# A change to a kernel

A Trainium2 kernel in raw Bass. Each change is traced through the code before it is run; then its result is given, and at the end why.

## The inputs

From the reference program:

~~~python
D_MODEL = 1024
BATCH = 1
SEQ = 1024
DEPTH = 1
CHUNK = 64
Q_BLOCK = 128
EPS = 1e-6
MIX_WIDTH = D_MODEL
SB_HEAD_DIM = 64
SB_HEADS = (MIX_WIDTH // 2) // SB_HEAD_DIM
SB_WIDTH = SB_HEADS * SB_HEAD_DIM
MLA_V = 64
MLA_HEADS = (MIX_WIDTH - SB_WIDTH) // MLA_V
MLA_WIDTH = MLA_HEADS * MLA_V
MLA_NOPE = 64
MLA_ROPE = 32
MLA_Q_RANK = 384
MLA_KV_RANK = 256
ROPE_THETA = 10000.0
IN_SPLITS = (SB_WIDTH, SB_WIDTH, SB_WIDTH, MLA_Q_RANK, MLA_KV_RANK, MLA_ROPE)
IN_WIDTH = sum(IN_SPLITS)
MEM_TOKENS = 256
MEM_HEADS = 4
MEM_HEAD_DIM = D_MODEL // MEM_HEADS
N_GROUPS = 4
EXPERTS_PER_GROUP = 4
N_EXPERTS = N_GROUPS * EXPERTS_PER_GROUP
EXPERT_TOP_K = 2
EXPERT_FF = 512
kernel_name = "hybrid_stickbreak_mla_mem_hmoe_layer"
~~~

The reference program's inputs, by name, type and shape:

~~~text
x: float32 [1, 1024, 1024]
mem: float32 [1, 256, 1024]
positions: int32 [1, 1024]
norm_mix_g: float32 [1024]
w_in: float32 [1024, 2208]
mla_q_norm_g: float32 [384]
w_uq: float32 [384, 768]
mla_kv_norm_g: float32 [256]
w_ukv: float32 [256, 1024]
mla_qn_g: float32 [64]
mla_qr_g: float32 [32]
mla_kn_g: float32 [64]
mla_kr_g: float32 [32]
sb_out_g: float32 [512]
mla_out_g: float32 [512]
w_o: float32 [1024, 1024]
norm_mem_g: float32 [1024]
mem_src_g: float32 [1024]
w_mq: float32 [1024, 1024]
w_mkv: float32 [1024, 2048]
mem_qhead_g: float32 [256]
mem_khead_g: float32 [256]
w_mo: float32 [1024, 1024]
norm_moe_g: float32 [1024]
w_group: float32 [1024, 4]
b_group: float32 [4]
w_router: float32 [1024, 16]
b_router: float32 [16]
w_gate: float32 [16, 1024, 512]
w_up: float32 [16, 1024, 512]
w_down: float32 [16, 512, 1024]
~~~

## The kernel

This version passes the check below. Parts that the changes do not touch are left out, as marked.

~~~python
import math
import numpy as np
import concourse.bass as bass
from concourse import mybir
from contextlib import ExitStack
F32 = mybir.dt.float32
F32R = mybir.dt.float32r
BF16 = mybir.dt.bfloat16
I32 = mybir.dt.int32
ACT = mybir.ActivationFunctionType
ALU = mybir.AluOpType
AX = mybir.AxisListType
P = 128
SEQ, DM, MEM = 1024, 1024, 256
T, DC, MT = SEQ // P, DM // P, MEM // P
EPS = 1e-6
HEADS, HD = 8, 64
PAIRS = HEADS // 2
# ... lines 19 to 22 left out
SBW = HEADS * HD
# ... lines 24 to 26 left out
MH, MHD = 4, 256
NG, EG = 4, 4
NE, FF = NG * EG, 512
FC = FF // P
GRP = 4
# ... lines 32 to 35 left out
TAB = SLOTS + 2
PARTS = 4
BIG = 64.0
class Steps:
    def __init__(self, eng, own):
        self.eng, self.own, self.counts, self.last = eng, own, {}, None
    def __call__(self, ins, sem=None):
        sem = self.own if sem is None else sem
        self.counts[sem.name] = self.counts.get(sem.name, 0) + 1
        ins.then_inc(sem, 1)
        self.last = (sem, self.counts[sem.name])
    def settle(self):
        self.eng.wait_ge(*self.last)
def blocks(kind, u):
    return GRP * (UNITS[kind][u][1] + 1)
GROUPS = (("w_v", 2 * SBW, SBW), ("w_q", 0, SBW), ("w_k", SBW, SBW), ("w_cq", MLA0, QR), ("w_ckv", MLA0 + QR, KVR + ROPE),
# ... lines 52 to 58 left out
ORDER = [*range(T)]
FIRST = {"sb": 1, "mla": 0}
def row(kind, n):
    u, k = divmod(n, ROWS)
    first = 1 if kind == "sb" or u < PAIRS else 0
    return u, (k // 2 + first) % GRP, k % 2
ROW_STEPS = {("sb", 8): {-1: (0, 1), 0: (2,), 2: (3,), 3: (4,), 4: (5,), 5: (6,), 6: (7,)},
# ... lines 66 to 68 left out
             ("mla", "last short"): {j: (2 * j, 2 * j + 1) for j in range(4)}}
SCORE_STEPS = {("sb", 8): {0: (2, 3), 3: (4, 5), 5: (6, 7)},
# ... lines 71 to 73 left out
               ("mla", "last short"): {j: (2 * j + 2, 2 * j + 3) for j in range(3)}}
def plan(table, kind, u):
    return table[kind, "last short" if kind == "mla" and u == PAIRS - 1 else blocks(kind, u)]
# ... lines 77 to 82 left out
def transposition_rounds():
    rounds = []
    def add(kind, key, engine, n=2):
        for half in range(n):
            rounds.append(((kind, key, half), engine))
# ... lines 88 to 113 left out
    for j in range(T):
        if j == T - 1:
            add("hT", 0, "dve")
        add("stats", j, "dve", 1)
    for j in range(T - 1):
        add("mqT", j, "act")
        add("hT", j + 1, "dve")
        if j >= 1:
# ... lines 122 to 129 stand in the diff
        add("router", j, "dve", 1)
    add("rank", 0, "dve", 1)
    return rounds
def moe_layer(nc, x, mem, positions, norm_mix_g, w_in, mla_q_norm_g, w_uq, mla_kv_norm_g, w_ukv,
              mla_qn_g, mla_qr_g, mla_kn_g, mla_kr_g, sb_out_g, mla_out_g, w_o, norm_mem_g,
              mem_src_g, w_mq, w_mkv, mem_qhead_g, mem_khead_g, w_mo, norm_moe_g, w_group, b_group,
              w_router, b_router, w_gate, w_up, w_down, out, debug=None):
    ROUNDS = transposition_rounds()
    ROUND = {key: i for i, (key, _) in enumerate(ROUNDS)}
    LAST = {(kind, u): ROUND[kind, u, blocks(kind, u) - 1, 1] for kind in ("sb", "mla") for u in range(N_UNITS)}
    EMPTIED = []
    seen = {"act": 0, "dve": 0}
    for _, engine in ROUNDS:
        seen[engine] += 1
        EMPTIED.append((engine, seen[engine]))
# ... lines 145 to 150 left out
    with ctx:
        def sem(name):
            return ctx.enter_context(nc.semaphore(name))
        def small(name, shape, dt=F32):
            return ctx.enter_context(nc.sbuf_tensor(name, shape, dt))
        ARENA = 50720
        arena = small("arena", [P, ARENA])
        base = nc.sbuf_base - 4 * ARENA
        def over(name, dt, at, *dims):
            assert at + math.prod(dims) <= ARENA
            return nc.alloc_sbuf_tensor_at(name, [P, *dims], dt, offset=base + 4 * at)
        psum = ctx.enter_context(nc.psum_tensor("psum", [P, 8, 512], F32))
        def cut(at, *dims):
            n = math.prod(dims)
            assert at + n <= ARENA
            v = arena[:, at:at + n]
# ... lines 167 to 179 left out
        for g, (name, _, n) in enumerate(GROUPS):
            at = 24576 if g % 2 else 16384
            w_raw.append(cut(at, DC, n))
            w_split.append((over(name + "_high", F32R, at + DC * n, DC, n), over(name + "_rest", F32R, at, DC, n)))
# ... lines 184 to 200 left out
        def row_buffers(kind, first, second):
            bufs = {}
            for b, at in ((0, first), (1, second)):
                for r in range(GRP):
                    n = P * (GRP + r + 1)
                    if b == 0 or not last_row(kind, r):
                        for a in range(2):
                            bufs[r, a, b] = cut(at, n)
                            at += n
# ... lines 210 to 224 left out
        p_short, at = {}, 44288
        for b in range(2):
            for r in range(GRP):
                for a in range(2):
                    if b == 0 and r in (0, 3):
                        p_short[r, a, b] = cut(39424 + (P * GRP if r == 0 else 0) * 2 + P * (r + 1) * a, P * (r + 1))
                    else:
                        p_short[r, a, b] = cut(at, P * (r + 1))
                        at += P * (r + 1)
# ... lines 234 to 239 left out
        wmq_split = (over("w_mq_high", F32R, 32768, DC, DM), over("w_mq_rest", F32R, 24576, DC, DM))
        mvo_raw = over("mvo_raw", F32, 0, DC, DM)
        mvo_split = (over("mvo_high", F32R, 16384, DC, DM), over("mvo_rest", F32R, 0, DC, DM))
# ... lines 243 to 246 left out
        h1T = (over("h1T_high", F32R, 40960, DC, P), over("h1T_rest", F32R, 41984, DC, P))
        h1T_first = (h1T[0], over("h1T_rest_of_tile_0", F32R, 43008, DC, P))
        mq_sb = cut(43008, DM)
        mqT = cut(44032, DC, P)
        mp = cut(45056, MH, MEM)
        mpT = (over("mem_probs_high", F32R, 45056, DC, P), over("mem_probs_rest", F32R, 46080, DC, P))
        tn = mq_sb
        tT = mqT
# ... lines 255 to 266 left out
        mp_last = cut(40960, MH, MEM)
        eq, og, sel, sel2, o1, o2, o12 = (cut(40960 + T * EG * i, T, EG) for i in range(7))
        by_group = cut(41184, T * EG, NG)
# ... lines 270 to 280 left out
        ident = small("ident", [P, P])
        before = small("before", [P, P])
# ... lines 283 to 285 left out
        rtmp = small("rtmp", [P, 5, P])
        mix_sum = rtmp[:, 0:2, :]
        lane = rtmp[:, 2, :]
        slot_no = rtmp[:, 3, 0:TAB]
# ... lines 290 to 301 left out
        kr_all = rtmp[:, 3:5, :].rearrange("p a (b c) -> p (a b) c", c=ROPE)
# ... lines 303 to 317 left out
        m4 = small("m4", [P, MH])
        v4 = small("v4", [P, MH])
        sc = small("sc", [P, MH])
        mmx = small("mmx", [P, MH])
        mnb = small("mnb", [P, MH])
        mrs = small("mrs", [P, MH])
        mri = small("mri", [P, MH])
# ... lines 325 to 331 stand in the diff
        extra = cut(48768, NE)
        ends_0 = cut(48784, NE + 1)
        ends = ends_0[:, 1:NE + 1]
        s4 = cut(48896, 3, T, EG)
        tie4 = small("tie4", [P, EG])
        slotf = small("slotf", [P, SLOTS])
# ... lines 338 to 371 left out
        s_t = sem("transposition_bank_full")
        s_te = {"act": sem("transposition_bank_emptied_by_act"), "dve": sem("transposition_bank_emptied_by_dve")}
# ... lines 374 to 377 left out
        s_wmo = [sem(f"w_mo_loaded{h}") for h in range(MH)]
# ... lines 379 to 407 left out
        s_wql = sem("w_mq_rest_ready")
        s_mvo = [sem(f"mvo_reloaded{i}") for i in range(4)]
        s_mvh = sem("mvo_high_ready")
        s_mvl = sem("mvo_rest_ready")
# ... lines 412 to 417 left out
        s_om = sem("mix_product")
        s_h1 = sem("half_of_mix_added")
        s_h1q = sem("h1_mean_square")
        s_hth1 = sem("h1T_high_ready")
        s_mph = sem("mem_probs_high_ready")
        s_msc = sem("mem_scores_full")
# ... lines 424 to 429 stand in the diff
        s_mop = sem("mem_output_product")
        s_h2 = sem("h2_ready")
        s_h2q = sem("h2_mean_square")
        s_tn = sem("moe_input_ready")
        s_tnd = sem("moe_input_stored")
        s_wr = sem("router_loaded")
# ... lines 436 to 473 left out
        s_act = sem("act_own")
# ... lines 475 to 478 left out
        def bank(i):
            return psum[:, i, :]
# ... lines 481 to 487 left out
        def pair(i):
            return psum[:, 2 * i:2 * i + 2, :].rearrange("p a b -> p (a b)")
        def out_pair(n):
            return pair((2, 1, 3)[n % 3])
        def mix_of(a, j):
            return mix_split[a][:, j % 2, :, :] if j else mix_first[a][:, :, :]
        def scores_of(kind, n):
            if kind == "mla" and n < ROWS * PAIRS:
                return bank(2 + n % 4)
            return pair(1 + n % 2)
        @block.sync
        def _(sp):
            def rows(t):
                return slice(t * P, (t + 1) * P)
            def load_tile(n):
                if n >= XIN:
                    sp.wait_ge(s_t, ROUND[("x", n - XIN, 1)] + 1)
# ... lines 505 to 518 left out
            first = chunks(w_in, GROUPS[0][1], GROUPS[0][1] + SBW)
            for i in range(4):
                sp.dma_start(w_raw[0][:, 2 * i:2 * i + 2, :], first[:, 2 * i:2 * i + 2, :]).then_inc(s_w0[i], 16)
# ... lines 522 to 526 left out
            with nc.allow_non_contiguous_dma(reason="small gain vectors laid along the partitions"):
# ... lines 528 to 541 left out
                sp.dma_start(wr[:, :, 0:NG], w_group.rearrange("(c p) e -> p c e", p=P)).then_inc(s_wr, 16)
                sp.dma_start(wr[:, :, NG:NG + NE], w_router.rearrange("(c p) e -> p c e", p=P)).then_inc(s_wr, 16)
                sp.dma_start(br[:, 0:NG], b_group.partition_broadcast(P)).then_inc(s_wr, 16)
                sp.dma_start(br[:, NG:NG + NE], b_router.partition_broadcast(P)).then_inc(s_wr, 16)
# ... lines 546 to 564 left out
            sp.wait_ge(s_te["act"], EMPTIED[ROUND[("mk", 1, 1)]][1])
# ... lines 566 to 595 left out
            for i in range(4):
                sp.dma_start(mvo_raw[:, 2 * i:2 * i + 2, :],
                             mvo_dram[:, 2 * DM * i:2 * DM * (i + 1)].rearrange("p (a b) -> p a b", a=2)).then_inc(s_mvo[i], 16)
            for j in range(T):
                if j == T - 2:
                    sp.wait_ge(s_mq, T)
# ... lines 602 to 620 left out
            last = sp.snap(n_slots - 1)
# ... lines 622 to 632 left out
        def _(pool):
# ... lines 634 to 667 left out
            whole = rtmp[:, 4, :].bitcast(I32)
# ... lines 669 to 708 left out
        def _(act):
# ... lines 710 to 713 left out
            def empty(key, dst, src):
                i = ROUND[key]
                act.wait_ge(s_t, i + 1)
                do(act.activation(dst, src, ACT.Copy), s_te["act"])
# ... lines 718 to 730 left out
            def input_high(key, dst):
                for half in range(2):
                    i = ROUND[(*key, half)]
                    act.wait_ge(s_t, i + 1)
# ... lines 735 to 761 left out
            def down_turned(kind, i):
                j = ROUND[(kind, i, 0)]
                act.wait_ge(s_t, j + 1)
                first, n = (0, 3) if kind == "cq" else (3, 2)
# ... lines 766 to 853 left out
            def mem_key_turned(m):
                for half in range(2):
                    j = ROUND[("mk", m, half)]
                    act.wait_ge(s_t, j + 1)
# ... lines 858 to 883 left out
            def attention(kind, bufs, s_done, one):
# ... lines 885 to 894 left out
                for u in range(N_UNITS):
# ... lines 896 to 902 left out
                    for j in range(-1, blocks(kind, u)):
# ... lines 904 to 910 left out
                        if kind == "mla" and u >= PAIRS and j in (2, 5):
# ... lines 912 to 914 left out
                            do(act.activation(wo_split[0][:, c, :], wo_raw[:, c, :], ACT.Copy, scale=gmix[:, c:c + 1]), s_woh)
# ... lines 916 to 918 left out
            def up_turned(kind, i):
                for half in range(2):
                    j = ROUND[(kind, i, half)]
                    act.wait_ge(s_t, j + 1)
                    do(act.activation((mkT_h if kind == "kf" else mqT_h)[0:QK, 4 * half:4 * half + 4, i * P:(i + 1) * P],
                                      bank(j % 2)[0:QK, :].rearrange("p (a b) -> p a b", a=4), ACT.Copy,
                                      scale=gk96[0:QK, 0:1] if kind == "kf" else 1.0), s_te["act"])
            for i in range(T):
                if i < T:
# ... lines 928 to 932 left out
                    if i >= 3:
                        act.wait_ge(s_t, ROUND[("kf", i - 3, 1)] + 1)
                    for half in range(2):
                        hs = slice(4 * half, 4 * half + 4)
                        kv = bank(6 + half).rearrange("p (a b) -> p a b", a=4)
                        do(act.activation(sq_k[:, i % 2, hs, :], kv[:, :, 0:NOPE], ACT.Square, scale=rkv))
                        do(act.activation(kf[:, hs, 0:NOPE], kv[:, :, 0:NOPE], ACT.Copy, scale=rkv))
                        do(act.activation(v_mla[:, i, 4 * half * HD:(4 * half + 4) * HD].rearrange("p (a b) -> p a b", a=4),
                                          kv[:, :, NOPE:NOPE + HD], ACT.Copy, scale=rkv), s_q3 if half else None)
                if i >= 2:
                    up_turned("kf", i - 2)
                if i < T:
                    act.wait_ge(s_p3, 2 * i + 2)
                    if i >= 3:
                        act.wait_ge(s_t, ROUND[("qf", i - 3, 1)] + 1)
                    for half in range(2):
                        hs = slice(4 * half, 4 * half + 4)
                        src = bank(4 + half)[:, 0:4 * QK].rearrange("p (a b) -> p a b", a=4)
                        do(act.activation(sq_q[:, i % 2, hs, :], src, ACT.Square, scale=rq))
                        do(act.activation(qf[:, hs, :], src, ACT.Copy, scale=rq), s_q3 if half else None)
                if i >= 2:
                    up_turned("qf", i - 2)
            def exps(n):
# ... lines 956 to 959 left out
                if before_ >= 0:
                    act.wait_ge(s_t, LAST["mla", before_] + 1)
# ... lines 962 to 965 left out
            def tile_of(j):
                return slice(ORDER[j] * P, (ORDER[j] + 1) * P)
            def mix_high_and_square(j):
                do(act.activation(mix_of(0, j), mixT[:, :, tile_of(j)], ACT.Copy), s_mxh)
# ... lines 970 to 973 left out
            def wide(key2, dst, sem_=None):
                for half in range(2):
                    i = ROUND[(*key2, half)]
                    act.wait_ge(s_t, i + 1)
                    do(act.activation(dst[:, 4 * half:4 * half + 4, :].rearrange("p a b -> p (a b)"), bank(i % 2), ACT.Copy),
                       sem_ if sem_ is not None else s_te["act"])
            def mean_square_of(j, to, sem_):
                do(act.activation(junk_b[:, 0:DM].rearrange("p (a b) -> p a b", a=DC), mixT[:, :, tile_of(j)],
                                  ACT.Square, scale=DM ** -0.5, accum_out=to), sem_)
                do.settle()
            def high(s, part, used, steps=range(PARTS)):
# ... lines 985 to 988 left out
                for c in steps:
                    k = slice(n * c, n * c + n)
                    act.activation(split[part][0][:, k, :], stage[part][:, k, :], ACT.Copy).then_inc(s_hi[part], 1)
            act.wait_ge(s_t, LAST["mla", N_UNITS - 1] + 1)
            act.wait_ge(s_pos, 32)
            for j in range(T):
# ... lines 995 to 1001 left out
                if j >= 2:
                    act.wait_ge(s_h1, 2 * (j - 1))
                    mean_square_of(j - 2, mst[:, j - 2:j - 1], s_h1q)
                act.wait_ge(s_wmq[j], 16)
                do(act.activation(wmq_split[0][:, j, :], wmq_raw[:, j, :], ACT.Copy, scale=ghq[:, j:j + 1]), s_wqh)
            wide(("hT", 0), h1T[0], s_hth1)
# ... lines 1008 to 1026 stand in the diff
                    do(act.activation(dst[:, h, :], pair(2)[:, MEM * h:MEM * (h + 1)], ACT.Exp, scale=sc[:, h:h + 1],
                                      bias=mnb[:, h:h + 1], accum_out=mrs[:, h:h + 1]), s_me)
            for j in range(T - 1):
                if j >= 2:
                    act.wait_ge(s_t, ROUND[("router", j - 2, 0)] + 1)
                wide(("mqT", j), mqT)
                wide(("hT", j + 1), h1T[0], s_hth1)
# ... lines 1034 to 1044 stand in the diff
            act.wait_ge(s_mop, T - 1)
            wide(("pT", T - 1), mpT[0], s_mph)
            act.wait_ge(s_h2, T - 1)
            mean_square_of(T - 2, m2[:, 0:1], s_h2q)
            wide(("tT", T - 2), tT)
            high(0, 0, None)
            def last_squares(half):
# ... lines 1052 to 1057 left out
            act.wait_ge(s_t, ROUND[("router", T - 2, 0)] + 1)
            last_squares(1)
            wide(("tT", T - 1), tT)
            act.wait_ge(s_rt, 1)
            act.wait_ge(s_hg, 2)
            do(act.activation(tn, tn, ACT.Copy, scale=rt2[:, 0:1]), s_tn)
# ... lines 1064 to 1066 left out
            def rows_high(s):
                for half in range(2):
                    act.wait_ge(s_xt, 2 * s + 1 + half)
                    act.activation(xT[0][:, 4 * half:4 * half + 4, :].rearrange("p a b -> p (a b)"), bank(half),
                                   ACT.Copy).then_inc(s_xh, 1)
# ... lines 1072 to 1078 left out
            with act.Fori(0, n_slots) as s:
# ... lines 1080 to 1082 left out
                for half in range(2):
                    act.wait_ge(s_ht, 2 * s + 1 + half)
                    act.activation(hTe[0][:, 2 * half:2 * half + 2, :].rearrange("p a b -> p (a b)"),
                                   bank(5 - 2 * half)[:, 0:2 * P], ACT.Copy).then_inc(s_hth, 1)
# ... lines 1087 to 1092 left out
                for half in range(2):
                    act.activation(ysb[:, 512 * half:512 * half + 512], bank(6 + half), ACT.Copy).then_inc(s_yo, 1)
                high(s + 1, 1, None, (1, 2, 3))
        @block.vector
        def _(dve):
            do = Steps(dve, s_dve)
            def one(ins, sem_=None):
                do(ins, sem_)
                do.settle()
            def rsqrt(y, v, sem_=None):
# ... lines 1103 to 1117 left out
                one(dve.tensor_tensor(y, y, w, ALU.mult), sem_)
            def rotate(v, cos_, sin_):
                n = v.shape[1]
                a, b = v[:, :, 0:HALF], v[:, :, HALF:ROPE]
                t0, t1, t2 = (rtmp[:, i, 0:n * HALF].rearrange("p (a b) -> p a b", a=n) for i in range(3))
# ... lines 1123 to 1125 left out
                do(dve.tensor_tensor(a, t0, t1, ALU.subtract))
                one(dve.tensor_tensor(b, b, cos_, ALU.mult))
                one(dve.tensor_tensor(b, b, t2, ALU.add))
            def rstds(pair_):
                dve.wait_ge(s_sq, 2 * pair_ + 2)
                c = slice(2 * pair_, 2 * pair_ + 2)
                one(dve.tensor_scalar(ms[:, c], ms[:, c], EPS, None, ALU.add))
                rsqrt(rr[:, c], ms[:, c], s_rr)
            def input_rest(key, split_):
                for half in range(2):
                    i = ROUND[(*key, half)]
                    v = (slice(None), slice(4 * half, 4 * half + 4), slice(key[1] * P, (key[1] + 1) * P))
# ... lines 1138 to 1154 left out
            def angles():
# ... lines 1156 to 1169 left out
                def wrap(v, w, sem_=None):
# ... lines 1171 to 1174 left out
                    one(dve.tensor_scalar(v, v, PI, -PI, ALU.min, ALU.max), sem_)
# ... lines 1176 to 1245 left out
            def out_rows(kind, u, s_prod, s_copied, chunk0):
# ... lines 1247 to 1249 left out
                if kind == "sb":
                    last = v_lastT[:, p, GRP * g:GRP * g + GRP].unsqueeze(2).to_broadcast([P, GRP, P])
# ... lines 1252 to 1255 left out
            dve.wait_ge(s_te["act"], EMPTIED[ROUND["last_values", 0, 0]][1])
            for n in range(ROWS * N_UNITS):
# ... lines 1258 to 1263 left out
                if before_ >= 0:
                    dve.wait_ge(s_t, LAST["sb", before_] + 1)
# ... lines 1266 to 1314 left out
            def w_o_rest(u):
                for c in range(2 * (u - PAIRS), 2 * (u - PAIRS) + 2):
                    dve.wait_ge(s_woh, c + 1)
                    do(dve.scalar_tensor_tensor(out=wo_split[1][:, c, :], in0=wo_raw[:, c, :], scalar=gmix[:, c:c + 1],
                                                in1=wo_split[0][:, c, :].bitcast(F32), op0=ALU.mult, op1=ALU.subtract), s_wol)
            def maxima(n):
                L = P * (row("mla", n)[1] + 1)
                src = psum[:, 2 + n % 4:4 + n % 4, :]
                both = slice(n % 4, n % 4 + 2)
# ... lines 1324 to 1327 left out
            def scale_both(n):
                both = slice(n % 4, n % 4 + 2)
# ... lines 1330 to 1357 left out
            def rest(s, part, steps):
                n = (DC if part < 2 else FC) // PARTS
                for c in steps:
                    k = slice(n * c, n * c + n)
                    dve.wait_ge(s_hi[part], PARTS * s + c + 1)
                    ins = dve.tensor_tensor(split[part][1][:, k, :], stage[part][:, k, :],
                                            split[part][0][:, k, :].bitcast(F32), ALU.subtract)
                    if c % 2:
                        ins.then_inc(s_lo[part], 1)
            def tile_of(j):
                return slice(ORDER[j] * P, (ORDER[j] + 1) * P)
            def turned_rest(key, dst, ready, n):
                for half in range(2):
                    i = ROUND[(*key, half)]
                    dve.wait_ge(ready, 2 * n + half + 1)
                    v = slice(4 * half, 4 * half + 4)
                    do(dve.tensor_tensor(dst[1][:, v, :], bank(i % 2).rearrange("p (a b) -> p a b", a=4),
                                         dst[0][:, v, :].bitcast(F32), ALU.subtract), s_te["dve"])
            def mix_rest(j):
                dve.wait_ge(s_mxh, j + 1)
                do(dve.tensor_tensor(mix_of(1, j), mixT[:, :, tile_of(j)], mix_of(0, j).bitcast(F32), ALU.subtract), s_mxl)
# ... lines 1379 to 1390 left out
            for j in range(T):
                if j == T - 1:
                    turned_rest(("hT", 0), h1T_first, s_hth1, 0)
                i_ = ROUND["stats", j, 0]
                dve.wait_ge(s_t, i_ + 1)
                one(dve.tensor_scalar(st2[:, :], bank(i_ % 2)[:, 0:2], 1.0 / SBW, EPS, ALU.mult, ALU.add), s_te["dve"])
# ... lines 1397 to 1406 left out
                one(dve.scalar_tensor_tensor(out=h1v, in0=part_bank(2 * j + 1), scalar=r2[:, 1:2], in1=h1v,
                                             op0=ALU.mult, op1=ALU.add), s_h1)
                if j + 2 < T:
                    mix_rest(j + 2)
                dve.wait_ge(s_wqh, j + 1)
                do(dve.scalar_tensor_tensor(out=wmq_split[1][:, j, :], in0=wmq_raw[:, j, :], scalar=ghq[:, j:j + 1],
# ... lines 1413 to 1419 stand in the diff
            def h2_made(j):
                dve.wait_ge(s_mop, j + 1)
                h2v = h2[:, :, tile_of(j)]
                one(dve.tensor_tensor(h2v, pair(3).rearrange("p (a b) -> p a b", a=DC), h2v, ALU.add), s_h2)
            def moe_input(j):
                dve.wait_ge(s_h2q, j + 1)
                one(dve.tensor_scalar(m2[:, :], m2[:, :], EPS, None, ALU.add))
                rsqrt(rt2[:, :], m2[:, :])
                if j + 1 < T:
                    dve.wait_ge(s_t, ROUND[("mqT", j + 1, 1)] + 1)
                if j >= 1:
                    dve.wait_ge(s_tnd, 16 * j)
                do(dve.scalar_tensor_tensor(out=tn.rearrange("p (a b) -> p a b", a=DC), in0=h2[:, :, tile_of(j)],
# ... lines 1433 to 1439 stand in the diff
            dve.wait_ge(s_h1q, T)
# ... lines 1441 to 1454 stand in the diff
                one(dve.tensor_reduce(mmx[:, :], pair(2).rearrange("p (a b) -> p a b", a=MH), AX.X, ALU.max))
                one(dve.tensor_tensor(mmx[:, :], mmx[:, :], sc[:, :], ALU.mult))
                do(dve.tensor_scalar(mnb[:, :], mmx[:, :], -1.0, None, ALU.mult), s_mnb)
            def probabilities(j, v):
                dve.wait_ge(s_me, MH * (j + 1))
# ... lines 1460 to 1476 stand in the diff
            do(dve.tensor_copy(marks[:, T, :], tiny[:, 0:1].to_broadcast([P, NE])))
            do(dve.memset(ends_0[:, 0:1], 0.0))
            probabilities(T - 1, mp_last)
            h2_made(T - 2)
            turned_rest(("pT", T - 1), mpT, s_mph, T - 1)
            moe_input(T - 2)
            logits(T - 2)
            rest(0, 0, (0, 1))
            last = tile_of(T - 1)
            def last_h2(half):
                v = slice(4 * half, 4 * half + 4)
# ... lines 1488 to 1491 left out
                one(dve.tensor_tensor(h2[:, v, last], bank(2 + half).rearrange("p (a b) -> p a b", a=4), h2[:, v, last],
# ... lines 1493 to 1495 left out
                do(dve.tensor_tensor(tn[:, 512 * half:512 * half + 512].rearrange("p (a b) -> p a b", a=4), h2[:, v, last],
# ... lines 1497 to 1503 left out
            logits(T - 1)
            do.settle()
            gl = lg[:, :, 0:NG]
# ... lines 1507 to 1516 left out
            def outer(dst, group, expert):
                return dve.tensor_tensor(dst.rearrange("p t (g e) -> p t g e", g=NG), group.unsqueeze(3).to_broadcast([P, T, NG, EG]),
                                         expert.unsqueeze(2).to_broadcast([P, T, NG, EG]), ALU.mult)
            one(dve.tensor_reduce(gmax, gl, AX.X, ALU.max))
            first_of(gmax, gl, og)
            one(dve.tensor_tensor(by_group.rearrange("p (t e) g -> p t e g", t=T),
                                  lg[:, :, NG:NG + NE].rearrange("p t (g e) -> p t e g", g=NG),
                                  og.unsqueeze(2).to_broadcast([P, T, EG, NG]), ALU.mult))
# ... lines 1525 to 1532 left out
            do(dve.tensor_tensor(s4[:, 1, :, :], gl, over(gmax, NG), ALU.subtract))
            one(dve.tensor_tensor(rsm[:, 7, :], top2, top1, ALU.subtract), s_lgd)
            do(outer(mark[:, 0:T, :], og, o1))
            one(outer(mark[:, T:2 * T, :], og, o2))
            j = ROUND[("rank", 0, 0)]
            dve.wait_ge(s_t, j + 1)
# ... lines 1539 to 1543 left out
            one(dve.scalar_tensor_tensor(out=place, in0=along(ends_0[:, 0:NE]), scalar=float(P), in1=ranks,
                                         op0=ALU.mult, op1=ALU.add), s_te["dve"])
# ... lines 1546 to 1556 left out
            for c in range(2):
                v = slice(c * T, c * T + T)
# ... lines 1559 to 1561 left out
                for v in (slice(c * T, c * T + T // 2), slice(c * T + T // 2, c * T + T)):
# ... lines 1563 to 1590 left out
            def rows_rest(s):
                for half in range(2):
                    v = slice(4 * half, 4 * half + 4)
                    dve.wait_ge(s_xh, 2 * s + 1 + half)
                    dve.tensor_tensor(xT[1][:, v, :], bank(half).rearrange("p (a b) -> p a b", a=4),
                                      xT[0][:, v, :].bitcast(F32), ALU.subtract).then_inc(s_xl, 1)
# ... lines 1597 to 1603 left out
            with dve.Fori(0, n_slots) as s:
                for half, full in enumerate((s_ua, s_ub)):
                    cols = slice(256 * half, 256 * half + 256)
# ... lines 1607 to 1612 left out
                for half in range(2):
                    v = slice(2 * half, 2 * half + 2)
                    dve.wait_ge(s_hth, 2 * s + 1 + half)
                    dve.tensor_tensor(hTe[1][:, v, :], bank(5 - 2 * half)[:, 0:2 * P].rearrange("p (a b) -> p a b", a=2),
                                      hTe[0][:, v, :].bitcast(F32), ALU.subtract).then_inc(s_htl, 1)
# ... lines 1618 to 1623 left out
        def _(pe):
            def begin(key):
                i = ROUND[key]
                if i >= 2:
                    engine, count = EMPTIED[i - 2]
                    pe.wait_ge(s_te[engine], count)
                return bank(i % 2)
            def turn(key, blocks):
                dst = begin(key)
                at = 0
                for src in blocks:
                    rows = src.shape[-1]
                    mm = pe.transpose(dst[0:rows, at:at + P], src, ident[:, :])
                    at += P
                mm.then_inc(s_t, 1)
            def product(dst, pairs_, sem_=None):
                n = len(pairs_)
                for i, (a, b) in enumerate(pairs_):
                    mm = pe.matmul(dst, a, b, start=(i == 0), stop=(i == n - 1))
                if sem_ is not None:
                    mm.then_inc(sem_, 1)
            def halves(pair_, lhs, rhs, sem_, n=DC):
                for half in range(2):
                    product(bank(2 * pair_ + half), [(lhs(k), rhs(k, half)) for k in range(n)],
                            sem_ if half else None)
            def split_product(dst, n, lhs, rhs, sem_=None, ks=None, ready=None):
                for k in (range(n) if ks is None else ks):
                    if ready is not None:
                        pe.wait_ge(s_wl, ready + k + 1)
                    for i, (a, b) in enumerate(((0, 0), (0, 1), (1, 0))):
                        mm = pe.matmul(dst, lhs(a, k), rhs(b, k), start=(k == 0 and i == 0), stop=(k == n - 1 and i == 2))
                if sem_ is not None:
                    mm.then_inc(sem_, 1)
            def project(g, i, ks=range(DC)):
# ... lines 1658 to 1661 left out
                ready = DC * g if i == 0 else None
# ... lines 1663 to 1686 left out
            def x_split(t):
                pe.wait_ge(s_te["dve"], EMPTIED[ROUND[("x", t, 1)]][1])
# ... lines 1689 to 1700 left out
            for p in range(PAIRS):
                mm = pe.transpose(dst[:, p * T:(p + 1) * T], v_last[:, p * P:(p + 1) * P], ident[0:T, 0:T])
            mm.then_inc(s_t, 1)
# ... lines 1704 to 1710 left out
            def mem_split(m):
                pe.wait_ge(s_te["dve"], EMPTIED[ROUND[("mem", m, 1)]][1])
# ... lines 1713 to 1747 left out
            def attention(kind, rows, bufs, s_full, s_free, s_ready, s_prod, s_copied, scores, value, between):
                def weigh(u, j):
# ... lines 1750 to 1752 left out
                    pe.wait_ge(s_te["act"], EMPTIED[i][1])
# ... lines 1754 to 1759 left out
                def score(u, ks):
# ... lines 1761 to 1763 left out
                    last, deep = rows_[-1][0], 2
                    if kind == "mla" and last <= ROWS * PAIRS:
                        deep = 3 if last == ROWS * PAIRS else 4
                    if last >= deep:
                        pe.wait_ge(s_free, last + 1 - deep)
                    if kind == "mla" and last == ROWS * PAIRS + ROWS - 2:
                        pe.wait_ge(s_te["act"], EMPTIED[ROUND["qf", T - 1, 1]][1])
                    for at in range(0, L, 512):
                        for n, r, a in rows_:
                            end = min(L, at + 512)
                            lhs, rhs = scores(p, a, GRP * g + r)
                            mm = pe.matmul(scores_of(kind, n)[:, at:end], lhs, rhs(at, end), start=True, stop=True)
                            if end == L:
                                mm.then_inc(s_full, 1)
# ... lines 1778 to 1785 left out
                for u in range(N_UNITS):
# ... lines 1787 to 1790 left out
                    for j in range(nj):
                        r0 = max(0, j - GRP * g)
                        for a in range(2):
                            dst = begin((kind, u, j, a))
                            for r in range(r0, GRP):
                                mm = pe.transpose(dst[:, r * P:(r + 1) * P], rows(u, r, a)[:, j * P:(j + 1) * P], ident[:, :])
                            mm.then_inc(s_t, 1)
# ... lines 1798 to 1814 left out
            pe.wait_ge(s_te["act"], EMPTIED[ROUND[("mk", MT - 1, 1)]][1])
# ... lines 1816 to 1820 left out
            half_of = lambda a: slice(HD * a, HD * a + HD)
# ... lines 1822 to 1831 left out
            for i in range(T):
                at = slice(i * P, (i + 1) * P)
                if i >= 1:
                    pe.wait_ge(s_q3, 2 * i - 1)
                for half in range(2):
                    product(bank(6 + half), [(cT[:, 3 + k, at], w_kv[k][half]) for k in range(2)],
# ... lines 1838 to 1843 left out
                for half in range(2):
                    product(bank(4 + half)[:, 0:4 * QK],
                            [(cT[:, k, at], w_q[:, k, 4 * QK * half:4 * QK * (half + 1)]) for k in range(3)],
# ... lines 1847 to 1856 left out
            pe.wait_ge(s_te["act"], EMPTIED[ROUND[("qf", GRP - 1, 1)]][1])
# ... lines 1858 to 1860 left out
            def split_half(dst, n, lhs, w, cols, ks, sem_=None, ready=None):
                for k in ks:
                    if ready is not None:
                        pe.wait_ge(ready, k + 1)
                    for i, (a, b) in enumerate(((0, 0), (0, 1), (1, 0))):
                        mm = pe.matmul(dst, lhs[a][:, k, :], w[b][:, k, cols], start=(k == ks[0] and k % n == 0 and i == 0),
                                       stop=(k % n == n - 1 and i == 2))
                if sem_ is not None:
                    mm.then_inc(sem_, 1)
            def turn_tile(kind, j):
                at = slice(ORDER[j] * P, (ORDER[j] + 1) * P)
                for half in range(2):
                    turn((kind, j, half), [mixT[:, 4 * half + c, at] for c in range(4)])
            first, second = slice(0, 512), slice(512, 1024)
            pe.wait_ge(s_e, 8 * HEADS)
            for j in range(T):
                pe.wait_ge(s_mxl, j + 1)
                if j == T - 1:
                    turn_tile("hT", 0)
                lhs = [mix_of(a, j) for a in range(2)]
                for part in range(2):
# ... lines 1882 to 1886 left out
                    for half in range(2):
                        split_half(out_pair(n)[:, 512 * half:512 * half + 512], 4, lhs, wo_split, (first, second)[half],
                                   range(4 * part, 4 * part + 4), s_om if half else None,
                                   s_wol if j == 0 and half == 0 else None)
                    if part == 0:
                        pe.wait_ge(s_msq, j + 1)
                        dst = begin(("stats", j, 0))
                        for c in range(2):
# ... lines 1895 to 1908 stand in the diff
                    pe.wait_ge(s_te["act"], EMPTIED[ROUND[("tT", j, half)]][1])
                    for k in range(4 * half, 4 * half + 4):
# ... lines 1911 to 1921 stand in the diff
                    pe.wait_ge(s_mk1, 16)
                if j >= 1:
                    pe.wait_ge(s_me, MH * j)
                pe.wait_ge(s_te["act"], EMPTIED[ROUND[("mqT", j, 1)]][1])
                for h in range(MH):
                    product(pair(2)[:, MEM * h:MEM * (h + 1)],
                            [(mqT[:, 2 * h + c, :], mkT1[:, 2 * h + c, :]) for c in range(2)],
                            s_msc if h == MH - 1 else None)
            def turn_probabilities(j, v):
                pe.wait_ge(s_mp, j + 1)
                for half in range(2):
                    turn(("pT", j, half), [v[:, 2 * half + c // 2, (c % 2) * P:(c % 2 + 1) * P] for c in range(4)])
            for j in range(T - 1):
# ... lines 1935 to 1941 stand in the diff
                turn_probabilities(j, mp)
                split_half(bank(3), DC, h1T, wmq_split, second, range(4, DC), s_mq)
# ... lines 1944 to 1955 stand in the diff
            split_half(bank(6), DC, mpT, mvo_split, first, range(6, DC))
            split_half(bank(7), DC, mpT, mvo_split, second, range(DC), s_mop)
            turn_probabilities(T - 1, mp_last)
            pe.wait_ge(s_h2, T - 1)
            turn_tile("tT", T - 2)
            split_done("pT", T - 1, 0)
            split_half(bank(2), DC, mpT, mvo_split, first, range(4))
            split_done("pT", T - 1, 1)
            split_half(bank(2), DC, mpT, mvo_split, first, range(4, DC), s_half)
            route(T - 2)
            split_half(bank(3), DC, mpT, mvo_split, second, range(DC), s_mop)
            at = slice(ORDER[T - 1] * P, (ORDER[T - 1] + 1) * P)
            for half in range(2):
                pe.wait_ge(s_h2, T + half)
                turn(("tT", T - 1, half), [mixT[:, 4 * half + c, at] for c in range(4)])
            route(T - 1)
            pe.wait_ge(s_rm, 1)
            dst = begin(("rank", 0, 0))
            pe.matmul(dst[:, 0:(T + 1) * NE], before_r, marks.rearrange("p t e -> p (t e)"), start=True, stop=False)
            for t in range(T):
                mm = pe.matmul(dst[:, (t + 1) * NE:(T + 1) * NE].rearrange("p (t e) -> p t e", e=NE), ones_r,
                               marks[:, t, :].unsqueeze(1).to_broadcast([P, T - t, NE]), start=False, stop=(t == T - 1))
            mm.then_inc(s_t, 1)
            for c in range(2 * T):
                if c % (T // 2) == 0:
                    pe.wait_ge(s_ab, c // (T // 2) + 1)
                mm = pe.matmul(bank(6)[:, 0:TAB], onehot[:, c, :], token_at[:, c, :], start=(c == 0), stop=(c == 2 * T - 1))
            mm.then_inc(s_tab, 1)
            def share_table(cs):
                for c in cs:
                    mm = pe.matmul(bank(7)[:, 0:2 * TAB], onehot[:, c, :], share_at[:, c, :, :].rearrange("p a s -> p (a s)"),
                                   start=(c == 0), stop=(c == 2 * T - 1))
                return mm
            def rows_in(s):
                pe.wait_ge(s_xg, 16 * s + 16)
                for half in range(2):
                    for c in range(4):
                        at = (4 * half + c) * P
                        mm = pe.transpose(bank(half)[:, c * P:(c + 1) * P], xg[:, at:at + P], ident[:, :])
                    mm.then_inc(s_xt, 1)
# ... lines 1996 to 1999 left out
            pe.wait_ge(s_te["dve"], EMPTIED[ROUND[("rank", 0, 0)]][1])
# ... lines 2001 to 2004 left out
            with pe.Fori(0, n_slots) as s:
# ... lines 2006 to 2011 left out
                for half, full in enumerate((s_ua, s_ub)):
                    cols = slice(256 * half, 256 * half + 256)
                    for part in range(2):
                        if half == 0:
                            weights(s, 1, part)
                        split_product(bank(3 + half)[:, 0:256], DC, rows, lambda b, k: split[1][b][:, k, cols],
                                      full if part else None, range(4 * part, 4 * part + 4))
                for half in range(2):
                    pe.wait_ge(s_h, 2 * s + 1 + half)
                    for c in range(2):
                        at = (2 * half + c) * P
                        mm = pe.transpose(bank(5 - 2 * half)[:, c * P:(c + 1) * P], hrow[:, at:at + P], ident[:, :])
                    mm.then_inc(s_ht, 1)
# ... lines 2025 to 2054 left out
~~~

## The check

Each version is built for the chip and then run in the instruction-level simulator with its race detector on. The run must end, and the outputs must be finite and agree with the reference within bounds. A version can fail by a data race, a semaphore race, a deadlock, NaN or inf, wrong values, a read of memory that it has not written, or a refusal by the build. The simulator fills memory that was never written with NaN and refuses most reads of bytes that still belong to an earlier tile.

## Change 1, to the kernel above

~~~diff
--- before.py
+++ after.py
@@ -122,8 +122,11 @@
             add("tT", j - 1, "act")
         add("pT", j, "dve")
         if j >= 1:
-            add("router", j - 1, "dve", 1)
+            add("router", j - 1, "act", 1)
+            if j < T - 2:
+                add("logits", j - 1, "dve", 1)
     add("mqT", T - 1, "act")
+    add("logits", T - 3, "dve", 1)
     add("pT", T - 1, "dve")
     for j in (T - 2, T - 1):
         add("tT", j, "act")
@@ -325,7 +328,11 @@
         m2 = singles[:, 1:2]
         m2_last = mst[:, 2 * T:2 * T + 2]
         rt2 = singles[:, 2:3]
-        wr = small("wr", [P, DC, NG + NE])
+        STRIP = 32
+        wr_all = small("wr", [P, DC * (NG + NE) + STRIP - NG - NE])
+        wr = wr_all[:, 0:DC * (NG + NE)].rearrange("p (a b) -> p a b", a=DC)
+        strips = rtmp[:, 0, :]
+        choose = rtmp[:, 1, 0:NG + NE]
         br = small("br", [P, NG + NE])
         lg = small("lg", [P, T, NG + NE])
         rsm = cut(48640, 16, T)
@@ -424,6 +431,8 @@
         s_mnb = sem("mem_maximum_ready")
         s_me = sem("mem_exp_ready")
         s_mp = sem("mem_probabilities_ready")
+        s_mqf = sem("mem_query_first_half")
+        s_cho = sem("choice_of_strips_made")
         s_mq = sem("mem_query_product")
         s_mqo = sem("mem_query_copied")
         s_mqs = sem("mem_query_scale_ready")
@@ -1008,19 +1017,24 @@
             for j in (T - 2, T - 1):
                 act.wait_ge(s_h1, 2 * (j + 1))
                 mean_square_of(j, mst[:, j:j + 1], s_h1q)
-            def query_squares(j):
-                act.wait_ge(s_mq, j + 1)
-                for h in range(MH):
+            def query_half(j, half):
+                act.wait_ge((s_mqf, s_mq)[half], j + 1)
+                for h in (2 * half, 2 * half + 1):
                     do(act.activation(junk_b[:, 0:MHD], pair(1)[:, MHD * h:MHD * (h + 1)], ACT.Square,
                                       scale=MHD ** -0.5, accum_out=m4[:, h:h + 1]))
                     do.settle()
                 if j >= 2:
                     act.wait_ge(s_tnd, 16 * (j - 1))
-                do(act.activation(mq_sb, pair(1), ACT.Copy), s_mqo)
-            for c in range(DC):
-                act.wait_ge(s_mvo[c // 2], 16)
-                do(act.activation(mvo_split[0][:, c, :], mvo_raw[:, c, :], ACT.Copy), s_mvh)
-            query_squares(0)
+                cols = slice(512 * half, 512 * half + 512)
+                do(act.activation(mq_sb[:, cols], pair(1)[:, cols], ACT.Copy), s_mqo)
+            def mvo_high(cs):
+                for c in cs:
+                    act.wait_ge(s_mvo[c // 2], 16)
+                    do(act.activation(mvo_split[0][:, c, :], mvo_raw[:, c, :], ACT.Copy), s_mvh)
+            mvo_high((0, 1))
+            query_half(0, 0)
+            mvo_high((2, 3))
+            query_half(0, 1)
             def exponentials(j, dst):
                 act.wait_ge(s_mnb, j + 1)
                 for h in range(MH):
@@ -1034,11 +1048,21 @@
                 if j >= 1:
                     act.wait_ge(s_h2, j)
                     mean_square_of(j - 1, m2[:, 0:1], s_h2q)
+                if j == 0:
+                    mvo_high((4, 5))
                 exponentials(j, mp)
+                if j == 0:
+                    mvo_high((6, 7))
                 if j >= 1:
                     wide(("tT", j - 1), tT)
                 wide(("pT", j), mpT[0], s_mph)
-                query_squares(j + 1)
+                query_half(j + 1, 0)
+                query_half(j + 1, 1)
+                if j >= 1:
+                    i = ROUND["router", j - 1, 0]
+                    if j >= 2:
+                        act.wait_ge(s_t, ROUND["logits", j - 2, 0] + 1)
+                    empty(("router", j - 1, 0), strips, bank(i % 2)[:, 0:P])
             act.wait_ge(s_t, ROUND[("router", T - 3, 0)] + 1)
             wide(("mqT", T - 1), mqT)
             exponentials(T - 1, mp_last)
@@ -1413,7 +1437,7 @@
                                             in1=wmq_split[0][:, j, :].bitcast(F32), op0=ALU.mult, op1=ALU.subtract), s_wql)
             r1, r1sq = rst[:, 0:T], rst[:, T:2 * T]
             def query_scale(j):
-                dve.wait_ge(s_mqo, j + 1)
+                dve.wait_ge(s_mqo, 2 * j + 2)
                 one(dve.tensor_scalar(v4[:, :], m4[:, :], r1sq[:, j:j + 1], EPS, ALU.mult, ALU.add))
                 rsqrt(sc[:, :], v4[:, :])
                 one(dve.tensor_scalar(sc[:, :], sc[:, :], r1[:, j:j + 1], MHD ** -0.5, ALU.mult, ALU.mult))
@@ -1433,7 +1457,7 @@
                                             scalar=rt2[:, 0:1], in1=moe_g.rearrange("p (a b) -> p a b", a=DC),
                                             op0=ALU.mult, op1=ALU.mult), s_tn)
             def logits(j):
-                i = ROUND[("router", j, 0)]
+                i = ROUND["logits" if j < T - 2 else "router", j, 0]
                 dve.wait_ge(s_t, i + 1)
                 do(dve.scalar_tensor_tensor(out=lg[:, ORDER[j], :], in0=bank(i % 2)[:, 0:NG + NE], scalar=rt2[:, 0:1],
                                             in1=br[:, :], op0=ALU.mult, op1=ALU.add), s_te["dve"])
@@ -1441,14 +1465,20 @@
             one(dve.tensor_scalar(r1sq, mst[:, 0:T], EPS, None, ALU.add))
             rsqrt(r1, r1sq)
             one(dve.tensor_tensor(r1sq, r1, r1, ALU.mult))
+            def mvo_rest(cs):
+                for c in cs:
+                    dve.wait_ge(s_mvh, c + 1)
+                    do(dve.tensor_tensor(mvo_split[1][:, c, :], mvo_raw[:, c, :], mvo_split[0][:, c, :].bitcast(F32),
+                                         ALU.subtract), s_mvl)
+            mvo_rest(range(4))
+            query_scale(0)
             dve.wait_ge(s_wr, 64)
+            do(dve.memset(wr_all[:, DC * (NG + NE):], 0.0))
             do(dve.tensor_tensor(wr[:, :, :], wr[:, :, :], gmoe[:, :].unsqueeze(2).to_broadcast([P, DC, NG + NE]), ALU.mult),
                s_wrs)
-            for c in range(DC):
-                dve.wait_ge(s_mvh, c + 1)
-                do(dve.tensor_tensor(mvo_split[1][:, c, :], mvo_raw[:, c, :], mvo_split[0][:, c, :].bitcast(F32),
-                                     ALU.subtract), s_mvl)
-            query_scale(0)
+            for i in range(1, P // STRIP):
+                here = ident[:, STRIP * i:STRIP * i + NG + NE]
+                one(dve.tensor_tensor(choose, ident[:, 0:NG + NE] if i == 1 else choose, here, ALU.add), s_cho)
             dve.wait_ge(s_moeg, 16)
             def softmax_maximum(j):
                 dve.wait_ge(s_msc, j + 1)
@@ -1460,17 +1490,20 @@
                 one(dve.reciprocal(mri[:, :], mrs[:, :]))
                 do(dve.tensor_tensor(v, v, mri[:, :].unsqueeze(2).to_broadcast([P, MH, MEM]), ALU.mult), s_mp)
             for j in range(T - 1):
+                if j >= 2:
+                    logits(j - 2)
                 if j >= 1:
                     h2_made(j - 1)
                 turned_rest(("hT", j + 1), h1T, s_hth1, j + 1)
                 softmax_maximum(j)
+                if j == 0:
+                    mvo_rest(range(4, DC))
                 if j >= 1:
                     moe_input(j - 1)
                 probabilities(j, mp)
                 turned_rest(("pT", j), mpT, s_mph, j)
-                if j >= 1:
-                    logits(j - 1)
                 query_scale(j + 1)
+            logits(T - 3)
             softmax_maximum(T - 1)
             do(dve.tensor_copy(ones_r, ones[:, :]))
             do(dve.tensor_copy(before_r, before[:, :]))
@@ -1895,14 +1928,29 @@
                             product(dst[:, c:c + 1], [(mix_sum[:, c, :], ones[:, 0:1])], s_t if c else None)
             def split_done(kind, j, half):
                 pe.wait_ge(s_te["dve"], EMPTIED[ROUND[(kind, j, half)]][1])
-            def whole(pair_, lhs, w, sem_, kind, j, ready=None, last=range(4, DC)):
+            def whole(pair_, lhs, w, sem_, kind, j, ready=None, last=range(4, DC), first_sem=None):
                 split_done(kind, j, 0)
                 split_half(bank(2 * pair_), DC, lhs, w, first, range(4), None, ready)
                 split_done(kind, j, 1)
-                split_half(bank(2 * pair_), DC, lhs, w, first, range(4, DC), None, ready)
+                split_half(bank(2 * pair_), DC, lhs, w, first, range(4, DC), first_sem, ready)
                 split_half(bank(2 * pair_ + 1), DC, lhs, w, second, range(4))
                 if last:
                     split_half(bank(2 * pair_ + 1), DC, lhs, w, second, last, sem_)
+            def route_in_strips(j):
+                dst = begin(("router", j, 0))
+                for half in range(2):
+                    pe.wait_ge(s_te["act"], EMPTIED[ROUND[("tT", j, half)]][1])
+                    for i in range(P // STRIP):
+                        k = 4 * half + i
+                        at = (NG + NE) * k
+                        mm = pe.matmul(dst[STRIP * i:STRIP * i + STRIP, 0:P], wr_all[:, at:at + STRIP], tT[:, k, :],
+                                       start=(half == 0), stop=(half == 1))
+                mm.then_inc(s_t, 1)
+            def add_strips(j):
+                pe.wait_ge(s_te["act"], EMPTIED[ROUND["router", j, 0]][1])
+                if j == 0:
+                    pe.wait_ge(s_cho, P // STRIP - 1)
+                product(begin(("logits", j, 0))[:, 0:NG + NE], [(strips, choose)], s_t)
             def route(j):
                 dst = begin(("router", j, 0))
                 for half in range(2):
@@ -1911,11 +1959,11 @@
                         mm = pe.matmul(dst[:, 0:NG + NE], tT[:, k, :], wr[:, k, :], start=(k == 0), stop=(k == DC - 1))
                 mm.then_inc(s_t, 1)
             pe.wait_ge(s_h1, 2 * T - 2)
-            whole(1, h1T_first, wmq_split, s_mq, "hT", 0, s_wql)
+            whole(1, h1T_first, wmq_split, s_mq, "hT", 0, s_wql, first_sem=s_mqf)
             pe.wait_ge(s_h1, 2 * T)
             def turn_query(j):
-                pe.wait_ge(s_mqo, j + 1)
-                for half in range(2):
+                for half in range(2):
+                    pe.wait_ge(s_mqo, 2 * j + 1 + half)
                     turn(("mqT", j, half), [mq_sb[:, (4 * half + c) * P:(4 * half + c + 1) * P] for c in range(4)])
             def memory_scores(j):
                 if j == 0:
@@ -1935,7 +1983,7 @@
                 turn_query(j)
                 turn_tile("hT", j + 1)
                 memory_scores(j)
-                whole(1, h1T, wmq_split, s_mq, "hT", j + 1, None, ())
+                whole(1, h1T, wmq_split, s_mq, "hT", j + 1, None, (), s_mqf)
                 if j >= 1:
                     pe.wait_ge(s_h2, j)
                     turn_tile("tT", j - 1)
@@ -1944,12 +1992,15 @@
                 if j == 1:
                     pe.wait_ge(s_wrs, 1)
                 if j >= 1:
-                    route(j - 1)
+                    route_in_strips(j - 1)
                 if j < T - 2:
                     whole(3, mpT, mvo_split, s_mop, "pT", j, s_mvl if j == 0 else None)
+                    if j >= 1:
+                        add_strips(j - 1)
             split_done("pT", T - 2, 0)
             split_half(bank(6), DC, mpT, mvo_split, first, range(4))
             turn_query(T - 1)
+            add_strips(T - 3)
             split_done("pT", T - 2, 1)
             split_half(bank(6), DC, mpT, mvo_split, first, range(4, 6))
             memory_scores(T - 1)
~~~

### Trace

1. The hunks in order.
- Rounds: `router` 0..T-3 becomes an `act` round; `logits` 0..T-3 are new `dve` rounds.
- Allocation: `wr` becomes a view of `wr_all` (160+12 = 172 columns). `strips` is `rtmp[:, 0, :]`, `choose` is `rtmp[:, 1, 0:20]`.
- Semaphores: `s_mqf`, `s_cho`.
- ACT setup: `query_squares` becomes `query_half(j, half)`, waiting on `s_mqf` or `s_mq` and writing half of `mq_sb`; `mvo_high` is spread out.
- ACT loop: two halves per tile, then `strips` copied from the router bank.
- DVE: `query_scale` waits `2 * j + 2`; `logits` reads the new round; the `mvo_rest` pieces move; pad memset; `choose` built; `logits(j - 2)` moves to the head of the trip.
- PE: `whole` gains `first_sem`; `route_in_strips` and `add_strips` are new; `turn_query` waits per half.

2. Round order on PE. Trip j issues mqT j, hT j+1, tT j-1, pT j, router j-1, logits j-1 (j < 6). Trip 6 ends at router 5; then come mqT 7, logits 5, pT 7. The list adds `mqT` T-1, `logits` T-3, `pT` T-1, which is the same order. Six rounds are added, so the parity of the last rounds is kept.

3. Emptying order. ACT increments `s_te["act"]` for mqT, tT, router in each trip, as in the list. DVE empties hT j+1 and pT j, then `logits(j-1)` at the head of trip j+1, before hT j+2. After trip 6 it runs `logits(T - 3)`, then pT 7. The `EMPTIED` counts therefore name the right instructions.

4. Could the new rounds deadlock? mqT j+1 half 1 begins after logits j-1 is emptied. DVE reaches that after `query_scale(j+1)`, which needs `s_mqo` from ACT trip j. ACT's halves need `s_mqf` and `s_mq` at j+2, both issued in PE trip j. For j = 0, `mvo_rest(range(4, DC))` needs `s_mvh` 8; ACT gives 7 and 8 after `exponentials(0)`, and `s_mnb` comes from DVE's preceding `softmax_maximum(0)`. PE's `s_mvl` waits follow. No cycle appears.

5. Strip arithmetic. Strip k reads columns 20k..20k+31; k = 7 reads 140..171, ending exactly at 172, and the memset fills 160..171. Columns 20..31 of a strip hold finite entries of the next chunk. `choose` sums `ident` columns at 0, 32, 64 and 96, so column e has ones at partitions e, 32+e, 64+e, 96+e, and rows 20..31 of every strip are zero. The product is the sum of four strips, each already the sum of chunks i and 4+i.

6. Accumulation. Four outputs at partitions 0, 32, 64, 96 of one bank each start at half 0 and add at half 1. The Trainium skill's PSUM page says that a starting matmul clears the bits of the bank only on the 32-partition quadrants it writes, so the four groups do not disturb one another. Four-quadrant outputs at those partitions match the column-tile positions.

7. `strips` reuse. ACT in trip j waits `ROUND["logits", j - 2, 0] + 1` for j >= 2 before rewriting it; PE reads it after `EMPTIED[ROUND["router", j, 0]]`. For `choose`, DVE has waited for the last `stats` round, which read `mix_sum` in the same bytes, and PE waits `s_cho` for 3. Other views of `rtmp` in omitted lines cannot be checked.

8. `rt2`: `logits(j-2)` in trip j precedes `moe_input(j-1)` in that trip, so it still sees the scale of tile j-2. The last, `logits(T - 3)`, precedes `moe_input(T - 2)`. The tT buffer: ACT rewrites `mqT` after the router j-2 round, which is still the matmul that reads `tT`.

9. PSUM side of the query halves. `query_half(j, 0)` reads bank 2 while PE fills bank 3. The next write of bank 2 comes after `turn_query`, whose second half waits `2 * j + 2`. The banks are separate and guarded.

10. SBUF side of the early half: what lies at `mq_sb`? `mq_sb = cut(43008, DM)` covers 43008..44031. For tiles 1 and later the left operand is `h1T`, 40960..43007, which is disjoint. For tile 0 it is `h1T_first = (h1T[0], over("h1T_rest_of_tile_0", F32R, 43008, DC, P))`. Its rest part covers 43008..44031 as well: the same bytes.

11. Before the change, ACT copied into `mq_sb` for tile 0 only after `act.wait_ge(s_mq, 1)`, incremented by the last matmul of both halves. Now `whole(1, h1T_first, wmq_split, s_mq, "hT", 0, s_wql, first_sem=s_mqf)` increments `s_mqf` after bank 2's range(4, DC). PE then issues bank 3 for range(4) and range(4, DC), with the a = 1 matmul reading `lhs[1][:, k, :]` at 43008+128k. ACT waits `s_mqf` for 1, does two squares, skips the `s_tnd` wait (j = 0), and copies to `mq_sb[:, 0:512]`, words 43008..43519, which are chunks 0..3 of that operand.

12. Does any other wait order them? Before the copy stand `mvo_high((0, 1))`, which waits for the reload DMAs, and earlier `s_h1` waits. None comes from a bank 3 matmul. `act.wait_ge(s_mq, 1)` stands in `query_half(0, 1)`, after the copy. On PE, nothing in the second half waits for ACT. The write and the reads of chunks 0..3 are unordered. They also overlap in time in all likelihood: bank 3's first four chunks are 12 matmuls of 512 columns, against two 256-column squares.

13. The second copy, words 43520..44031, follows `s_mq` 1 and is ordered. `m4` is safe: ACT's next squares follow `s_mnb`, which DVE raises after `query_scale`. `tn` in the same buffer is guarded by `s_tnd` for tiles 2 and up, and tile 1's halves precede `moe_input(0)`.

14. Ranking: the new strip path closes by its waits and counts. The forecast fault is the tile 0 write of `mq_sb[:, 0:512]` against PE's reads of `h1T_rest_of_tile_0` for bank 3. It has no ordering edge on any schedule and arises before the loop. Wrong query values could follow, but the race detector is expected to report the overlap first.

Verdict before the run: it fails with a data race (chance of passing: 4 in 100).

### Result

The version failed with a data race.

~~~text
RaceCondition: Single-core race (core 0)
WRITE(arena) without proper synchronization with prior op READ(h1T_rest_of_tile_0_86) which is PE instruction #3023, but this WRITE is only synchronized with PE instructions through #3020.
Prior Instruction I-9557 :  PE Matmult out=[dt.float32@psum_set+1536:[[4096, 128], [1, 512]]] in=[dt.float32r@w_mq_high_75_set+512:[[8192, 128], [1, 512]], dt.float32r@h1T_rest_of_tile_0_86_set:[[1024, 128], [1, 128]]] start_tensor_calc=False stop_tensor_calc=False tile_size=(128, 128) tile_position=(0, 0) 
Current Instruction I-2550 : ACT Activation wait:S[act_own]>=136 out=[dt.float32@arena_set+43008:[[50720, 128], [1, 512]]] in=[dt.float32@psum_set+1024:[[4096, 128], [1, 512]], 0, 1, 0] func=ActivationFunctionType.Copy  update:S[mem_query_copied]++1
~~~

## Trying a fix

Steps 10 to 12 found it. The ACT Copy I-2550 writes `arena` 43008..43519 from bank 2 (offset 1024) into `mq_sb`; PE's #3023, I-9557, writes bank 3 (offset 1536) and reads `h1T_rest_of_tile_0`. ACT is ordered only through #3020, where `s_mqf` leaves off.

~~~diff
--- before.py
+++ after.py
@@ -1027,4 +1027,6 @@
                     act.wait_ge(s_tnd, 16 * (j - 1))
                 cols = slice(512 * half, 512 * half + 512)
+                if j == 0:
+                    act.wait_ge(s_mq, 1)
                 do(act.activation(mq_sb[:, cols], pair(1)[:, cols], ACT.Copy), s_mqo)
             def mvo_high(cs):
~~~

The last bank 3 matmul increments `s_mq`, so tile 0's copy follows every read of the shared words; its first squares still start at `s_mqf`, and later tiles keep both early halves. No cycle arises: the tile 0 product waits for `s_wql` and the `hT` 0 rounds, not for `s_mqo` or `s_mvh`. No count changes and no memory is added. The remaining risk is a hidden fault in the strips, chiefly another user of `rtmp` in a left-out line. Chance of passing: 83 in 100.

The patched version passed the check.

The run confirms that the added wait orders the copy and that the check finds no second fault; the patched version was not run on a chip. The patch cures the fault. It gives up tile 0's early first copy and, as ACT works in order, holds `mvo_high((2, 3))` behind `s_mq` too. Splitting the squares from the copy and placing that call between them would free it. The plan's "both early halves" is wrong: for every tile only the first half starts at `s_mqf`, and the second half still waits for `s_mq`. The forecast's worry over `rtmp` rested on left-out lines.

## Why change 1 failed

The rule comes from the code and the message: a write must be ordered after every earlier read of the same bytes, and where another engine made the read, a chain of semaphore waits has to carry that order. The old `query_squares(0)` had it through `act.wait_ge(s_mq, j + 1)`. The Trainium skill's overview calls unsynchronised access to the same memory a real hazard, so a chip could read query values in place of the rest part; how often was not tested.

The trace in hindsight. The forecast was right, and by the real cause; steps 10 to 12 decided it. The overlap in time in step 12 is an estimate, which the detector does not need. Step 7 left other views of `rtmp` open because of omitted lines; the patched version keeps `strips` and `choose` unchanged, and the simulator raised nothing there. The same pass supports the counts and round order of steps 2 to 9 in the simulator.

To carry over. When a completion signal is split so that a consumer starts after the first half, list the buffers the consumer writes and check them against every operand the second half still reads, including first-trip special buffers placed at the same offset.
